# Transformer stack with mixed attention branches and streamed split-precision weights

A Trainium2 kernel in raw Bass, and a series of changes to it. Each change is traced through the code, then its result is given.

Weights stream by DMA from the SP queue into a ring of four `raw` slots. For each slot ScalarE copies `raw` to `high` as F32R, and VectorE subtracts `high` from `raw` and leaves the residual in `low`, which lies on the bytes of `raw`; TensorE then forms each product with these weights from three matmuls of high and low parts. `slot_loaded`, `high_split`, `low_split` and `slot_used` carry a slot from load to split to use and back to the loader. Each stage gives one method per engine, and named semaphores order PSUM banks and SBUF buffers between the engines inside a stage. Attention stages score a unit, form row maxima and exponentials, transpose the probabilities, multiply by the values and scale or copy out the result.

## The inputs

The reference program's inputs, by name, type and shape:

~~~text
x: float32 [1, 256, 1024]
rel_bias_table: float32 [32, 10]
norm_attn_pre: float32 [1, 1024]
norm_attn_post: float32 [1, 1024]
norm_ffn_pre: float32 [1, 1024]
norm_ffn_post: float32 [1, 1024]
w_in: float32 [1, 1024, 2992]
nsa_cmp_pos: float32 [1, 32, 64]
nsa_phi_k_w1: float32 [1, 2048, 128]
nsa_phi_k_w2: float32 [1, 128, 64]
nsa_phi_v_w1: float32 [1, 2048, 128]
nsa_phi_v_w2: float32 [1, 128, 64]
fox_forget_bias: float32 [1, 4]
mla_q_norm: float32 [1, 256]
mla_kv_norm: float32 [1, 128]
mla_w_uq: float32 [1, 256, 384]
mla_w_ukv: float32 [1, 128, 512]
w_branch_a: float32 [1, 256, 1024]
w_branch_b: float32 [1, 128, 1024]
w_branch_c: float32 [1, 256, 1024]
w_branch_d: float32 [1, 256, 1024]
w_merge_gate: float32 [1, 4, 1024, 1024]
w_o: float32 [1, 1024, 1024]
ffn_w_up: float32 [1, 1024, 5632]
ffn_conv_w: float32 [1, 3, 5632]
ffn_conv_b: float32 [1, 5632]
ffn_w_down: float32 [1, 2816, 1024]
mem_2: float32 [1, 256, 1024]
t5_bias_2: float32 [32, 12]
l0_ffn1_norm_2: float32 [1024]
l0_ffn1_wg_2: float32 [1024, 2816]
l0_ffn1_wu_2: float32 [1024, 2816]
l0_ffn1_wd_2: float32 [2816, 1024]
l0_mix_norm_2: float32 [1024]
l0_w_in_2: float32 [1024, 3656]
l0_a_q_norm_2: float32 [64]
l0_a_k_norm_2: float32 [64]
l0_idx_k_norm_2: float32 [64]
l0_b_q_norm_2: float32 [64]
l0_b_k_norm_2: float32 [64]
l0_b_lq1_2: float32 [64]
l0_b_lk1_2: float32 [64]
l0_b_lq2_2: float32 [64]
l0_b_lk2_2: float32 [64]
l0_b_subln_2: float32 [128]
l0_w_out_2: float32 [1024, 1024]
l0_mem_norm_2: float32 [1024]
l0_mem_src_norm_2: float32 [1024]
l0_mem_wq_2: float32 [1024, 512]
l0_mem_wkv_2: float32 [1024, 1024]
l0_mem_q_norm_2: float32 [128]
l0_mem_k_norm_2: float32 [128]
l0_mem_wo_2: float32 [512, 1024]
l0_ffn2_norm_2: float32 [1024]
l0_ffn2_wg_2: float32 [1024, 2816]
l0_ffn2_wu_2: float32 [1024, 2816]
l0_ffn2_wd_2: float32 [2816, 1024]
l1_ffn1_norm_2: float32 [1024]
l1_ffn1_wg_2: float32 [1024, 2816]
l1_ffn1_wu_2: float32 [1024, 2816]
l1_ffn1_wd_2: float32 [2816, 1024]
l1_mix_norm_2: float32 [1024]
l1_w_in_2: float32 [1024, 3072]
l1_c_q_norm_2: float32 [64]
l1_c_k_norm_2: float32 [64]
l1_c_rel_bias_2: float32 [513, 16]
l1_w_out_2: float32 [1024, 1024]
l1_mem_norm_2: float32 [1024]
l1_mem_src_norm_2: float32 [1024]
l1_mem_wq_2: float32 [1024, 512]
l1_mem_wkv_2: float32 [1024, 1024]
l1_mem_q_norm_2: float32 [128]
l1_mem_k_norm_2: float32 [128]
l1_mem_wo_2: float32 [512, 1024]
l1_ffn2_norm_2: float32 [1024]
l1_ffn2_wg_2: float32 [1024, 2816]
l1_ffn2_wu_2: float32 [1024, 2816]
l1_ffn2_wd_2: float32 [2816, 1024]
~~~

## The kernel

This version passes the check below. Parts that the changes do not touch are left out, as marked.

~~~python
import math
import numpy as np
import concourse.bass as bass
from concourse import mybir
F32 = mybir.dt.float32
F32R = mybir.dt.float32r
ACT = mybir.ActivationFunctionType
ALU = mybir.AluOpType
AX = mybir.AxisListType
P = 128
S = 256
NB = S // P
D = 1024
KT = D // P
DH = 64
FF = 2816
FT = FF // P
EPS = 1e-6
NEG = -1e30
TAKEN = -3e38
HALF = 512
SLOT = 2048
RING = 4
LEAD = 2
TOE = 384
TOP_K = S // 4
# ... lines 27 to 43 left out
    def __call__(self, tile, name):
        a, w = self.at[name]
        return tile[:, a:a + w]
CONST = Columns(ident=P, upto=P, ones=P, causal=S, cmp_mask=30, cmp_valid=2, cos=2 * 16, sin=2 * 16)
TABLE = Columns(hot_rel=TOE, hot_t5=TOE, rel_mask=TOE)
PARAM = Columns(mla_q=2, mla_kv=1, a_q=1, a_k=1, idx_k=1, b_q=1, b_k=1, subln=1, c_q=1, c_k=1,
                mq0=1, mk0=1, mq1=1, mk1=1, conv_w=3 * 2 * FT, conv_b=2 * FT, cmp_pos=32,
                w2k=P, w2v=DH, lam=4 * DH, f_bias=4, rel=10, t5=12)
ROWS = ["attn_pre", "ffn_pre", "attn_post", "ffn_post", "l0_ffn1", "l0_mix", "l0_src", "l0_mem", "l0_ffn2",
# ... lines 53 to 84 left out
class Matrix:
    def __init__(self, first, count, width):
        self.first, self.count, self.width = first, count, width
        self.per = SLOT // width
        self.slots = -(-count // self.per)
    def slot(self, i):
        return self.first + i // self.per
    def offset(self, i):
        return i % self.per * self.width
    def ends_slot(self, i):
        return i == self.count - 1 or i % self.per == self.per - 1
# ... lines 96 to 99 left out
def by_tile(w, width):
    return [w[t * P:(t + 1) * P, c * width:(c + 1) * width]
            for t in range(w.shape[0] // P) for c in range(w.shape[1] // width)]
# ... lines 103 to 122 left out
def stream_plan():
    plan = [("in_t", 15 * KT, P), ("in_n", 3 * KT, HALF), ("mla", 3, HALF), ("phi", 32, P)]
    for i in range(4):
        plan += [(f"branch{i}", 2 if i == 1 else 4, HALF), (f"gate{i}", 2 * KT, HALF)]
    plan += [("w_o", 2 * KT, HALF), ("up", FT * 2 * KT, P), ("down", 2 * FT, HALF)]
    for layer in range(2):
        plan += [(f"up1_{layer}", FT * 2 * KT, P), (f"down1_{layer}", 2 * FT, HALF)]
        if layer == 0:
            plan += [("even", 7 * KT, HALF), ("even_tail", KT, S), ("even_out", 2 * KT, HALF)]
        else:
            plan += [("odd", 6 * KT, HALF), ("odd_out", 2 * KT, HALF)]
        plan += [(f"wkv{layer}", 2 * KT, HALF), (f"wq{layer}", KT, HALF), (f"wo{layer}", 8, HALF)]
        plan += [(f"up2_{layer}", FT * 2 * KT, P), (f"down2_{layer}", 2 * FT, HALF)]
    out, first = {}, 0
    for name, count, width in plan:
        out[name] = Matrix(first, count, width)
        first += out[name].slots
    return out, first
# ... lines 141 to 143 left out
    def pairs(g, u):
        g, u = by_chunk(g, P), by_chunk(u, P)
        return [piece for f in range(FT) for piece in g[f * KT:(f + 1) * KT] + u[f * KT:(f + 1) * KT]]
# ... lines 147 to 205 left out
def pack_rows(x):
    first = [x[n][0] for n in ("norm_attn_pre", "norm_ffn_pre", "norm_attn_post", "norm_ffn_post")]
    rest = [x[f"l{layer}_{n}_2"] for layer in range(2)
            for n in ("ffn1_norm", "mix_norm", "mem_src_norm", "mem_norm", "ffn2_norm")]
    return np.stack(first + rest)
def pack_band_bias(x):
    table = x["l1_c_rel_bias_2"]
    return np.ascontiguousarray(table[511 - np.arange(TOE)].T)
NAMES = ["squares_ready", "sums_ready", "means_ready", "roots_ready", "rows_scaled", "tiles_turned",
         "turned_by_act", "turned_by_dve", "highs_ready", "banks_filled", "drained_by_act", "drained_by_dve",
         "gates_ready", "hidden_ready", "convolved", "scores_ready", "logits_ready", "probs_ready",
         "probs_turned", "probs_copied", "out_ready", "out_taken", "inputs_ready", "partial_ready",
         "act_step", "dve_step", "pool_step"]
class Steps:
    def __init__(self, engine, sem):
        self.engine, self.sem, self.n = engine, sem, 0
    def __call__(self, instruction):
        self.n += 1
        instruction.then_inc(self.sem, 1)
        self.engine.wait_ge(self.sem, self.n)
class Core:
    def __init__(self, nc, stream):
        self.nc = nc
        self.plan, self.slots = stream_plan()
        self.stream = stream
        self.top = -(-nc.sbuf_base // 64) * 64
        self.limit = nc.sbuf_usable_end
        t = self.tile
        raw_at = self.top
        self.raw = t("raw", [P, RING, SLOT])
        self.low = self.over("low", [P, RING, SLOT], F32R, raw_at)
        self.high = t("high", [P, RING, SLOT], F32R)
        self.h = t("h", [P, NB, D])
        self.xh = t("xh", [P, KT, S], F32R)
        self.xl = t("xl", [P, KT, S], F32R)
        arena = self.top
        self.u = t("u", [P, NB, 3720])
        self.o = t("o", [P, NB, D])
# ... lines 244 to 246 left out
        self.hl = self.over("hl", [P, FT, S], F32R, arena + FT * S * 4)
        turned = self.top
        self.t = t("t", [P, 24, S])
        self.oh = self.over("oh", [P, KT, S], F32R, turned)
        self.ol = self.over("ol", [P, KT, S], F32R, turned + KT * S * 4)
        xn = self.xn_at = self.top
        self.xn = t("xn", [P, NB, D])
        self.latent_h = self.over("latent_h", [P, 3, S], F32R, xn)
        self.latent_l = self.over("latent_l", [P, 3, S], F32R, xn + 3 * S * 4)
        self.forget = self.over("forget", [P, NB, 4, S], F32, xn)
        self.taken = self.over("taken", [P, NB, S], F32, xn)
        work = self.top
        self.logit = t("logit", [P, 2, 2, S])
        self.prob = t("prob", [P, 2, 2, S])
        self.prob_t = t("prob_t", [P, 2, 4, P])
        self.square = self.over("square", [P, 3, D], F32, work)
        self.bias = t("bias", [P, 16, S])
        self.gain = t("gain", [P, D])
        self.gain2 = t("gain2", [P, D])
        self.const = t("const", [P, CONST.n])
        self.param = t("param", [P, PARAM.n])
        self.stat = t("stat", [P, 80])
        self.nmax = t("nmax", [P, 64])
        self.den = t("den", [P, 64])
        self.rden = t("rden", [P, 64])
        self.small = t("small", [P, 192])
        self.ident = CONST(self.const, "ident")
        self.products = self.u[:, 1, 2600:3368].rearrange("p (b g h d) -> p b g h d", b=NB, g=3, h=2)
        self.bank = [nc.alloc_psum_tensor(f"bank{i}", [P, HALF], F32) for i in range(8)]
        sem = nc.alloc_semaphore
        self.slot_loaded = [sem(f"slot_loaded{i}") for i in range(RING)]
        self.high_split, self.low_split, self.slot_used = sem("high_split"), sem("low_split"), sem("slot_used")
        self.stage_done, self.loaded, self.stored = sem("stage_done"), sem("loaded"), sem("stored")
        self.bounced = sem("bounced")
        self.sets = [{n: sem(f"{n}_{'even' if i == 0 else 'odd'}") for n in NAMES} for i in range(2)]
        self.act_next = self.dve_next = 0
        self.loads = 0
    def tile(self, name, shape, dtype=F32):
        size = int(np.prod(shape[1:])) * 4
        out = self.nc.alloc_sbuf_tensor_at(name, shape, dtype, offset=self.top)
        self.top += -(-size // 64) * 64
        assert self.top <= self.limit, (name, self.top, self.limit)
        return out
    def over(self, name, shape, dtype, at):
        return self.nc.alloc_sbuf_tensor_at(name, shape, dtype, offset=at)
    def split_high(self, act, last):
        for n in range(self.act_next, min(last + LEAD, self.slots - 1) + 1):
            act.wait_ge(self.slot_loaded[n % RING], 16 * (n // RING + 1))
            act.activation(self.high[:, n % RING, :], self.raw[:, n % RING, :], ACT.Copy).then_inc(self.high_split, 1)
            self.act_next = n + 1
    def split_low(self, dve, last):
        for n in range(self.dve_next, min(last + LEAD, self.slots - 1) + 1):
            dve.wait_ge(self.high_split, n + 1)
            dve.tensor_tensor(self.low[:, n % RING, :], self.raw[:, n % RING, :],
                              self.high[:, n % RING, :].bitcast(F32), ALU.subtract).then_inc(self.low_split, 1)
            self.dve_next = n + 1
    def piece(self, pe, m, i, width=None):
        if i % m.per == 0:
            pe.wait_ge(self.low_split, m.slot(i) + 1)
        at, r = m.offset(i), m.slot(i) % RING
        cut = slice(at, at + (width or m.width))
        return self.high[:, r, cut], self.low[:, r, cut]
    def release(self, instruction, m, i):
        if m.ends_slot(i):
            instruction.then_inc(self.slot_used, 1)
    def signal(self, instruction, m, i, s):
        instruction.then_inc(self.slot_used if m.ends_slot(i) else s["banks_filled"], 1)
    def wait_output(self, engine, m, i, s, others):
        if m.ends_slot(i):
            engine.wait_ge(self.slot_used, m.slot(i) + 1)
        else:
            engine.wait_ge(s["banks_filled"], others)
def mm3(pe, out, left, right, start, stop):
    (lh, ll), (rh, rl) = left, right
    pe.matmul(out, lh, rh, start=start, stop=False)
    pe.matmul(out, lh, rl, start=False, stop=False)
    return pe.matmul(out, ll, rh, start=False, stop=stop)
def mm(pe, out, left, right, start, stop):
    return pe.matmul(out, left, right, start=start, stop=stop)
class Stage:
    def __init__(self, core):
        self.core = core
    def tensor(self, pe, s):
        pass
    def scalar(self, act, s):
        pass
    def vector(self, dve, s):
        pass
    def gpsimd(self, pool, s):
        pass
# ... lines 337 to 354 left out
    def tensor(self, pe, s):
        c = self.core
        pe.wait_ge(c.loaded, 80)
        mm(pe, c.bank[0][0:10, 0:TOE], PARAM(c.param, "rel")[0:32], TABLE(self.table, "hot_rel")[0:32],
           True, True).then_inc(s["out_ready"], 1)
        mm(pe, c.bank[1][0:12, 0:TOE], PARAM(c.param, "t5")[0:32], TABLE(self.table, "hot_t5")[0:32],
           True, True).then_inc(s["out_ready"], 1)
    def scalar(self, act, s):
        c = self.core
        act.wait_ge(c.loaded, 80)
        c.split_high(act, 0)
# ... lines 366 to 373 left out
class Loads:
    def __init__(self, *pairs):
        self.pairs = pairs
    def start(self, core, pool):
        for dst, src in self.pairs:
            pool.dma_start(dst, src).then_inc(core.loaded, 16)
            core.loads += 1
    def finish(self, core, pool):
        pool.wait_ge(core.loaded, 16 * core.loads)
def spread(rows, wide):
    heads = rows.shape[0]
    return wide[0:heads], bass.AP(tensor=rows.tensor, offset=rows.offset, ap=[[TOE, heads], [0, P], [1, TOE]])
def toeplitz(wide, heads):
    return bass.AP(tensor=wide.tensor, offset=wide.offset + P - 1, ap=[[TOE - 1, P], [P * TOE, heads], [1, S]])
class Turn(Stage):
# ... lines 389 to 399 left out
    def drained(self, engine, g):
        return sum(engine in b for b in self.by[:g + 1])
# ... lines 402 to 405 left out
    def tensor(self, pe, s):
        c = self.core
        for g, (need, sources, width, kind, dst, gain) in enumerate(self.groups):
            if need:
                pe.wait_ge(s["rows_scaled"], need)
            if g >= 4:
                if self.drained("act", g - 4):
                    pe.wait_ge(s["turned_by_act"], self.drained("act", g - 4))
                if self.drained("dve", g - 4):
                    pe.wait_ge(s["turned_by_dve"], self.drained("dve", g - 4))
            for j, src in enumerate(sources):
                last = pe.transpose(c.bank[g % 4][0:width, j * P:(j + 1) * P], src, self.core.ident)
            last.then_inc(s["tiles_turned"], 1)
    def scalar(self, act, s):
        c = self.core
        for i, (src, dst, gain, factor) in enumerate(self.segments):
            if i >= 3:
                act.wait_ge(s["sums_ready"], i - 2)
            h, w = src.shape[1], src.shape[2]
            sq = c.square[:, i % 3, 0:h * w].rearrange("p (h w) -> p h w", w=w)
            act.activation(sq, src, ACT.Square).then_inc(s["squares_ready"], 1)
        if self.segments:
            act.wait_ge(s["means_ready"], 1)
            act.activation(c.stat[:, 0:self.cols], c.stat[:, 0:self.cols], ACT.Sqrt).then_inc(s["roots_ready"], 1)
        for g, (need, sources, width, kind, dst, gain) in enumerate(self.groups):
            if "act" not in self.by[g]:
                continue
            act.wait_ge(s["tiles_turned"], g + 1)
            ps = c.bank[g % 4][0:width, 0:len(sources) * P].rearrange("p (n q) -> p n q", q=P)
            out = dst[0] if kind == "pair" else dst
            if gain is None:
                i = act.activation(out, ps, ACT.Copy)
            else:
                i = act.activation(out, ps, ACT.Copy, scale=gain)
            i.then_inc(s["turned_by_act"], 1)
    def vector(self, dve, s):
# ... lines 442 to 448 left out
        if self.segments:
            dve.wait_ge(s["sums_ready"], len(self.segments))
        for i, (src, dst, gain, factor) in enumerate(self.segments):
            h, w = src.shape[1], src.shape[2]
# ... lines 453 to 471 left out
        for g, (need, sources, width, kind, dst, gain) in enumerate(self.groups):
# ... lines 473 to 487 left out
            i.then_inc(s["turned_by_dve"], 1)
def norm_turn(core, src, gain, dst_h, dst_l, loads=None, norm=True):
    segments, groups = [], []
    for b in range(NB):
        rows = src[:, b:b + 1, :]
        if norm:
            segments.append((rows, core.xn[:, b:b + 1, :], gain, 1.0))
        rows = core.xn[:, b, :] if norm else src[:, b, :]
        for q in range(KT // 4):
            tiles = [rows[:, (4 * q + j) * P:(4 * q + j + 1) * P] for j in range(4)]
# ... lines 498 to 500 left out
class ProjectTurned(Stage):
    def __init__(self, core, name, tiles, loads=None):
        super().__init__(core)
        self.m, self.tiles, self.loads = core.plan[name], tiles, loads
        self.last = [(t + 1) * KT - 1 for t in range(tiles)]
        self.others = [sum(not self.m.ends_slot(i) for i in self.last[:t + 1]) for t in range(tiles)]
    def gpsimd(self, pool, s):
        if self.loads:
            self.loads.start(self.core, pool)
            self.loads.finish(self.core, pool)
    def tensor(self, pe, s):
        c = self.core
        for t in range(self.tiles):
            if t >= 4:
                pe.wait_ge(s["drained_by_act" if t % 2 == 0 else "drained_by_dve"], (t - 4) // 2 + 1)
            for k in range(KT):
                i = t * KT + k
                last = mm3(pe, c.bank[t % 4][:, 0:S], c.piece(pe, self.m, i), (c.xh[:, k, :], c.xl[:, k, :]),
                           k == 0, k == KT - 1)
            c.signal(last, self.m, i, s)
    def scalar(self, act, s):
        c = self.core
        for t in range(self.tiles):
            c.split_high(act, self.m.slot(self.last[t]))
            if t % 2 == 0:
                c.wait_output(act, self.m, self.last[t], s, self.others[t])
                act.activation(c.t[:, t, :], c.bank[t % 4][:, 0:S], ACT.Copy).then_inc(s["drained_by_act"], 1)
    def vector(self, dve, s):
        c = self.core
        for t in range(self.tiles):
            c.split_low(dve, self.m.slot(self.last[t]))
            if t % 2 == 1:
                c.wait_output(dve, self.m, self.last[t], s, self.others[t])
                dve.tensor_copy(c.t[:, t, :], c.bank[t % 4][:, 0:S]).then_inc(s["drained_by_dve"], 1)
class Project(Stage):
    def __init__(self, core, x, jobs, loads=None):
        super().__init__(core)
        self.x, self.jobs, self.loads = x, jobs, loads
        ends = [j[0].ends_slot(j[1] + len(j[2]) - 1) for j in jobs]
        self.others = [sum(not e for e in ends[:n + 1]) for n in range(len(jobs))]
    def gpsimd(self, pool, s):
        if self.loads:
            self.loads.start(self.core, pool)
            self.loads.finish(self.core, pool)
    def tensor(self, pe, s):
        c = self.core
        xh, xl = self.x
        for n, (m, i0, kts, width, dst) in enumerate(self.jobs):
            if n >= 2:
                pe.wait_ge(s["drained_by_act"], n - 1)
                pe.wait_ge(s["drained_by_dve"], n - 1)
            for j, k in enumerate(kts):
                w = c.piece(pe, m, i0 + j, width)
                for b in range(NB):
                    cut = slice(b * P, (b + 1) * P)
                    last = mm3(pe, c.bank[2 * (n % 2) + b][:, 0:width], (xh[:, k, cut], xl[:, k, cut]), w,
                               j == 0, j == len(kts) - 1)
                if j == len(kts) - 1:
                    c.signal(last, m, i0 + j, s)
                else:
                    c.release(last, m, i0 + j)
    def scalar(self, act, s):
        c = self.core
        for n, (m, i0, kts, width, dst) in enumerate(self.jobs):
            c.split_high(act, m.slot(i0 + len(kts) - 1))
            c.wait_output(act, m, i0 + len(kts) - 1, s, self.others[n])
            act.activation(dst[0], c.bank[2 * (n % 2)][:, 0:width], ACT.Copy).then_inc(s["drained_by_act"], 1)
    def vector(self, dve, s):
        c = self.core
        for n, (m, i0, kts, width, dst) in enumerate(self.jobs):
            c.split_low(dve, m.slot(i0 + len(kts) - 1))
            c.wait_output(dve, m, i0 + len(kts) - 1, s, self.others[n])
            dve.tensor_copy(dst[1], c.bank[2 * (n % 2) + 1][:, 0:width]).then_inc(s["drained_by_dve"], 1)
class Residual(Stage):
    def __init__(self, core, name, x, kts, factor=1.0, gain=None, loads=None):
        super().__init__(core)
        self.m, self.x, self.kts, self.factor, self.gain, self.loads = core.plan[name], x, kts, factor, gain, loads
    def gpsimd(self, pool, s):
        if self.loads:
            self.loads.start(self.core, pool)
            self.loads.finish(self.core, pool)
    def tensor(self, pe, s):
        c, m = self.core, self.m
        xh, xl = self.x
        for k in range(self.kts):
            self.input_wait(pe, s, k)
            for half in range(2):
                i = 2 * k + half
                w = c.piece(pe, m, i)
                for b in range(NB):
                    cut = slice(b * P, (b + 1) * P)
                    last = mm3(pe, c.bank[4 + 2 * b + half][:, :], (xh[:, k, cut], xl[:, k, cut]), w,
                               k == 0, k == self.kts - 1)
                c.release(last, m, i)
    def input_wait(self, pe, s, k):
        pass
    def scalar(self, act, s):
        c = self.core
        c.split_high(act, self.m.slot(self.m.count - 1))
        if self.gain is None:
            return
        act.wait_ge(c.slot_used, self.m.slot(self.m.count - 1) + 1)
        for b in range(NB):
            for half in range(2):
                act.activation(c.square[:, b, half * HALF:(half + 1) * HALF], c.bank[4 + 2 * b + half][:, :], ACT.Square,
                               accum_out=c.stat[:, 2 * b + half:2 * b + half + 1]).then_inc(s["squares_ready"], 1)
        act.wait_ge(s["means_ready"], 1)
        act.activation(c.stat[:, 4:6], c.stat[:, 4:6], ACT.Sqrt).then_inc(s["roots_ready"], 1)
    def vector(self, dve, s):
        c = self.core
        c.split_low(dve, self.m.slot(self.m.count - 1))
        step = Steps(dve, s["dve_step"])
        dve.wait_ge(c.slot_used, self.m.slot(self.m.count - 1) + 1)
        if self.gain is not None:
            dve.wait_ge(s["squares_ready"], 4)
# ... lines 616 to 631 left out
class Ffn(Residual):
    def __init__(self, core, up, down, factor=1.0, gain=None, conv=False, loads=None):
        super().__init__(core, down, (core.hh, core.hl), FT, factor, gain, loads)
        self.up, self.conv = core.plan[up], conv
    def tensor(self, pe, s):
        c = self.core
        for f in range(FT):
            if f >= 4:
                pe.wait_ge(s["hidden_ready"], f - 3)
            for part in range(2):
                for k in range(KT):
                    i = (2 * f + part) * KT + k
                    last = mm3(pe, c.bank[f % 4][:, part * S:(part + 1) * S], c.piece(pe, self.up, i),
                               (c.xh[:, k, :], c.xl[:, k, :]), k == 0, k == KT - 1)
                    c.release(last, self.up, i)
        super().tensor(pe, s)
    def input_wait(self, pe, s, k):
        pe.wait_ge(s["hidden_ready"], k + 1)
# ... lines 650 to 653 left out
    def scalar(self, act, s):
        c = self.core
        w = PARAM(c.param, "conv_w").rearrange("p (j f) -> p j f", j=3)
        bias = PARAM(c.param, "conv_b")
        for f in range(FT):
            c.split_high(act, self.up.first + f)
            ps = c.bank[f % 4]
            gate, value, silu, product = self.buffers(f)
            act.wait_ge(c.slot_used, self.up.first + f + 1)
            if f >= 2:
                act.wait_ge(s["gates_ready"], f - 1)
            if self.conv:
                act.activation(gate, ps[:, 0:S], ACT.Identity, bias=bias[:, f:f + 1], scale=w[:, 2, f:f + 1])
                act.activation(value, ps[:, S:HALF], ACT.Identity, bias=bias[:, FT + f:FT + f + 1],
                               scale=w[:, 2, FT + f:FT + f + 1]).then_inc(s["partial_ready"], 1)
                act.wait_ge(s["convolved"], f + 1)
                act.activation(silu, gate, ACT.Silu).then_inc(s["inputs_ready"], 1)
            else:
                act.activation(silu, ps[:, 0:S], ACT.Silu).then_inc(s["inputs_ready"], 1)
            act.wait_ge(s["gates_ready"], f + 1)
            act.activation(c.hh[:, f, :], product, ACT.Copy).then_inc(s["highs_ready"], 1)
        super().scalar(act, s)
# ... lines 676 to 704 left out
class Merge(Stage):
    TILES = ((0, 1), (2,), (3, 4), (5, 6))
    def tensor(self, pe, s):
        c = self.core
        for n in range(4):
            branch, gate = c.plan[f"branch{n}"], c.plan[f"gate{n}"]
            kts = self.TILES[n]
            if n:
                pe.wait_ge(s["out_taken"], 4 * n)
            for half in range(2):
                for j, k in enumerate(kts):
                    i = half * len(kts) + j
                    w = c.piece(pe, branch, i)
                    for b in range(NB):
                        cut = slice(b * P, (b + 1) * P)
                        last = mm3(pe, c.bank[4 + 2 * half + b][:, :], (c.oh[:, k, cut], c.ol[:, k, cut]), w,
                                   j == 0, j == len(kts) - 1)
                    c.release(last, branch, i)
            for half in range(2):
                for k in range(KT):
                    i = half * KT + k
                    w = c.piece(pe, gate, i)
                    for b in range(NB):
                        cut = slice(b * P, (b + 1) * P)
                        last = mm3(pe, c.bank[2 * half + b][:, :], (c.xh[:, k, cut], c.xl[:, k, cut]), w,
                                   k == 0, k == KT - 1)
                    c.release(last, gate, i)
    def scalar(self, act, s):
        c = self.core
        for n in range(4):
            gate = c.plan[f"gate{n}"]
            for half in range(2):
                c.split_high(act, gate.first + 2 * half + 1)
                act.wait_ge(c.slot_used, gate.first + 2 * half + 2)
                for b in range(NB):
                    q = 2 * half + b
                    if n:
                        act.wait_ge(s["out_taken"], 4 * (n - 1) + q + 1)
                    act.activation(c.square[:, q // 2, (q % 2) * HALF:(q % 2 + 1) * HALF], c.bank[q][:, :],
                                   ACT.Sigmoid).then_inc(s["gates_ready"], 1)
    def vector(self, dve, s):
        c = self.core
        step = Steps(dve, s["dve_step"])
        for n in range(4):
            gate = c.plan[f"gate{n}"]
            for half in range(2):
                c.split_low(dve, gate.first + 2 * half + 1)
                for b in range(NB):
                    q = 2 * half + b
# ... lines 754 to 762 left out
class Unit:
    def __init__(self, q, k, v, parts, scale, dv, finish, cols, bias=None, minus=False, extra=None):
        self.q, self.k, self.v, self.parts, self.scale, self.dv = q, k, v, parts, scale, dv
        self.finish, self.cols, self.bias, self.minus, self.extra = finish, cols, bias, minus, extra
        self.n, self.nk = len(q), sum(parts)
class Attention(Stage):
    def __init__(self, core, units, before=None, loads=None):
        super().__init__(core)
        self.units, self.before, self.loads = units, before, loads
    def gpsimd(self, pool, s):
        if self.loads:
            self.loads.start(self.core, pool)
            self.loads.finish(self.core, pool)
    def scores(self, i):
        u = self.units[i]
        return self.core.bank[i % 2][:, :].rearrange("p (n k) -> p n k", n=2)[:, 0:u.n, 0:u.nk]
    def tensor(self, pe, s):
        c, units = self.core, self.units
        def score(i):
            u = units[i]
            if i >= 2:
                pe.wait_ge(s["logits_ready" if units[i - 2].bias is not None else "probs_ready"], i - 1)
            ps = self.scores(i)
            for j in range(u.n):
                last = mm(pe, ps[:, j, :], u.q[j], u.k[j], True, True)
            last.then_inc(s["scores_ready"], 1)
        score(0)
        score(1)
        for i, u in enumerate(units):
            pe.wait_ge(s["probs_ready"], i + 1)
            if i >= 2:
                pe.wait_ge(s["probs_copied"], i - 1)
            for j in range(u.n):
                for t, size in enumerate(u.parts):
                    at = (j * len(u.parts) + t) * P
                    last = pe.transpose(c.bank[2 + i % 2][0:size, at:at + P],
                                        c.prob[:, i % 2, j, t * P:t * P + size], c.ident)
            last.then_inc(s["probs_turned"], 1)
            if i + 2 < len(units):
                score(i + 2)
            pe.wait_ge(s["probs_copied"], i + 1)
            if i >= 2:
                pe.wait_ge(s["out_taken"], i - 1)
            for j in range(u.n):
                for t, size in enumerate(u.parts):
                    last = mm(pe, c.bank[4 + i % 2][:, j * u.dv:(j + 1) * u.dv],
                              c.prob_t[0:size, i % 2, j * len(u.parts) + t, :], u.v[j][t],
                              t == 0, t == len(u.parts) - 1)
            last.then_inc(s["out_ready"], 1)
    def scalar(self, act, s):
        c, units = self.core, self.units
        c.split_high(act, -LEAD)
        def exp(i):
            u = units[i]
            act.wait_ge(s["logits_ready"], i + 1)
            if i >= 2:
                act.wait_ge(s["probs_turned"], i - 1)
            for j in range(u.n):
                src, scale = (c.logit[:, i % 2, j, 0:u.nk], 1.0) if u.bias is not None else (self.scores(i)[:, j, :], u.scale)
                col = u.cols.start + j * (u.cols.step or 1)
                last = act.activation(c.prob[:, i % 2, j, 0:u.nk], src, ACT.Exp, bias=c.nmax[:, col:col + 1],
                                      scale=scale, accum_out=c.den[:, col:col + 1])
            last.then_inc(s["probs_ready"], 1)
        exp(0)
        for i, u in enumerate(units):
            if i + 1 < len(units):
                exp(i + 1)
            act.wait_ge(s["probs_turned"], i + 1)
            if i >= 2:
                act.wait_ge(s["out_ready"], i - 1)
            size, tiles = u.parts[0], u.n * len(u.parts)
            act.activation(c.prob_t[0:size, i % 2, 0:tiles, :],
                           c.bank[2 + i % 2][0:size, 0:tiles * P].rearrange("p (n q) -> p n q", q=P),
                           ACT.Copy).then_inc(s["probs_copied"], 1)
    def vector(self, dve, s):
        c, units = self.core, self.units
        step = Steps(dve, s["dve_step"])
        def logits(i):
            u = units[i]
            dve.wait_ge(s["scores_ready"], i + 1)
            if i >= 2:
                dve.wait_ge(s["probs_ready"], i - 1)
            ps = self.scores(i)
            if u.bias is None:
                step(dve.tensor_reduce(c.nmax[:, u.cols], ps, AX.X, ALU.max, negate=True))
                dve.tensor_scalar(c.nmax[:, u.cols], c.nmax[:, u.cols], u.scale, None, ALU.mult)\
                   .then_inc(s["logits_ready"], 1)
                return
            t = c.logit[:, i % 2, 0:u.n, 0:u.nk]
            step(dve.scalar_tensor_tensor(t, ps, u.scale, u.bias, ALU.mult, ALU.subtract if u.minus else ALU.add))
            if u.extra is not None:
                step(dve.tensor_tensor(t, t, u.extra, ALU.add))
            dve.tensor_reduce(c.nmax[:, u.cols], t, AX.X, ALU.max, negate=True).then_inc(s["logits_ready"], 1)
        logits(0)
        for i, u in enumerate(units):
            if i + 1 < len(units):
                logits(i + 1)
            dve.wait_ge(s["out_ready"], i + 1)
            if i:
                dve.wait_ge(s["out_taken"], i)
            ps = c.bank[4 + i % 2][:, 0:u.n * u.dv].rearrange("p (n d) -> p n d", n=u.n)
            u.finish(dve, step, u, ps).then_inc(s["out_taken"], 1)
def scaled(core, dst, factor=None, add=False):
    def finish(dve, step, u, ps):
        r = core.rden[:, u.cols]
        step(dve.reciprocal(r, core.den[:, u.cols]))
        if factor is not None:
            step(dve.tensor_tensor(r, r, factor, ALU.mult))
        if not add:
            return dve.tensor_tensor(dst, ps, r.unsqueeze(2).to_broadcast([P, u.n, u.dv]), ALU.mult)
        for j in range(u.n):
            col = u.cols.start + j * (u.cols.step or 1)
            last = dve.scalar_tensor_tensor(dst[:, j, :], ps[:, j, :], core.rden[:, col:col + 1], dst[:, j, :],
                                            ALU.mult, ALU.add)
        return last
    return finish
def kept(core, dst):
    return lambda dve, step, u, ps: dve.tensor_copy(dst, ps)
class Compress(Stage):
    def __init__(self, core):
        super().__init__(core)
        c = core
        self.m = c.plan["phi"]
        free = c.u[:, 0, 2600:3720]
        self.x = free[:, 0:512].rearrange("p (l c) -> p l c", c=16)
        self.xh = c.over("blocks_h", [P, 32, 16], F32R, c.xn_at)
        self.xl = c.over("blocks_l", [P, 32, 16], F32R, c.xn_at + 512 * 4)
        self.g = free[:, 512:544].rearrange("p (a c) -> p a c", a=2)
        self.v = core.small[:, 0:DH]
        self.k = core.small[:, DH:DH + 16]
        self.lf = free[:, 560:568].rearrange("p (b h) -> p b h", b=NB)
        self.t1 = free[:, 576:584].rearrange("p (b h) -> p b h", b=NB)
        self.t2 = free[:, 592:600].rearrange("p (b h) -> p b h", b=NB)
        self.cq = free[:, 608:616].rearrange("p (b h) -> p b h", b=NB)
        self.spread = c.square[:, 0, :].rearrange("p (b h q) -> p b h q", b=NB, h=4)
        self.gates = core.small[:, 96:96 + 24].rearrange("p (b g) -> p b g", b=NB)
        self.cmp_gates = core.small[:, 128:136].rearrange("p (b h) -> p b h", b=NB)
    def tensor(self, pe, s):
        c = self.core
        pe.wait_ge(s["inputs_ready"], 1)
        for l in range(32):
            wh, wl = c.piece(pe, self.m, l)
            for part, rows in ((0, slice(0, DH)), (1, slice(DH, P))):
                last = mm3(pe, c.bank[part][:, 0:16], (wh[rows], wl[rows]), (self.xh[rows, l, :], self.xl[rows, l, :]),
                           l == 0, l == 31)
            c.release(last, self.m, l)
        pe.wait_ge(s["partial_ready"], 1)
        upto, ones = CONST(c.const, "upto"), CONST(c.const, "ones")
        mm(pe, c.bank[2][:, 0:4], upto, self.lf[:, 0, :], True, True)
        mm(pe, c.bank[2][:, 4:8], ones, self.lf[:, 0, :], True, False)
        mm(pe, c.bank[2][:, 4:8], upto, self.lf[:, 1, :], False, True).then_inc(s["scores_ready"], 1)
        for h in range(4):
            ps = c.bank[3 + h // 2][:, (h % 2) * S:(h % 2 + 1) * S]
            mm(pe, ps[:, 0:P], self.spread[:, 0, h, :], upto, True, True)
            mm(pe, ps[:, P:S], self.spread[:, 0, h, :], ones, True, False)
            last = mm(pe, ps[:, P:S], self.spread[:, 1, h, :], upto, False, True)
        last.then_inc(s["scores_ready"], 1)
        pe.wait_ge(s["gates_ready"], 1)
        mm(pe, c.bank[5][:, 0:16], PARAM(c.param, "w2k"), self.g[:, 0, :], True, True)
        mm(pe, c.bank[6][0:16, 0:DH], self.g[:, 1, :], PARAM(c.param, "w2v"), True, True).then_inc(s["out_ready"], 1)
    def scalar(self, act, s):
        c = self.core
        act.wait_ge(s["convolved"], 1)
        act.activation(self.xh[:, :, :], self.x, ACT.Copy).then_inc(s["highs_ready"], 1)
        c.split_high(act, self.m.first + self.m.slots - 1)
        step = Steps(act, s["act_step"])
        act.wait_ge(s["sums_ready"], 1)
        step(act.activation(self.t2, self.t1, ACT.Abs))
        step(act.activation(self.t2, self.t2, ACT.Exp, scale=-1.0))
        act.activation(self.t2, self.t2, ACT.Ln, bias=1.0).then_inc(s["means_ready"], 1)
        for b in range(NB):
            last = act.activation(self.gates[:, b, :], c.u[:, b, 128:140], ACT.Sigmoid)
        last.then_inc(s["roots_ready"], 1)
        act.wait_ge(c.slot_used, self.m.first + self.m.slots)
        act.activation(self.g[:, 0, :], c.bank[0][:, 0:16], ACT.Gelu_apprx_tanh)
        act.activation(self.g[:, 1, :], c.bank[1][:, 0:16], ACT.Gelu_apprx_tanh).then_inc(s["gates_ready"], 1)
# ... lines 939 to 1004 left out
class Dilated(Stage):
# ... lines 1006 to 1016 left out
    def scalar(self, act, s):
        act.wait_ge(s["inputs_ready"], 1)
        for b in range(NB):
            last = act.activation(self.e[:, b], self.e[:, b], ACT.Exp)
        last.then_inc(s["probs_ready"], 1)
    def vector(self, dve, s):
        step = Steps(dve, s["dve_step"])
# ... lines 1024 to 1028 left out
        last.then_inc(s["inputs_ready"], 1)
        dve.wait_ge(s["probs_ready"], 1)
        flat = lambda a: a.rearrange("p b g h -> p (b g h)")
        step(dve.tensor_tensor(self.core.stat[:, 16:28], flat(e), flat(den), ALU.mult))
# ... lines 1033 to 1048 left out
class Select(Stage):
# ... lines 1050 to 1058 left out
    def tensor(self, pe, s):
        c = self.core
        for i, (b, pair) in enumerate(self.units):
            nk = (b + 1) * P
            if i >= 2:
                pe.wait_ge(s["probs_ready"], i - 1)
            for j, h in enumerate(pair):
                last = mm(pe, c.bank[i % 2][:, j * S:j * S + nk], self.q(h)[:, b * P:(b + 1) * P],
                          self.k(h)[:, 0:nk], True, True)
            last.then_inc(s["scores_ready"], 1)
    def scalar(self, act, s):
        c = self.core
        for i, (b, pair) in enumerate(self.units):
            nk = (b + 1) * P
            act.wait_ge(s["scores_ready"], i + 1)
            if i >= 2:
                act.wait_ge(s["out_taken"], i - 1)
            ps = c.bank[i % 2][:, :].rearrange("p (j k) -> p j k", j=2)[:, :, 0:nk]
            act.activation(self.relu[:, i % 2, :, 0:nk], ps, ACT.Relu, scale=DH ** -0.5)\
               .then_inc(s["probs_ready"], 1)
    def vector(self, dve, s):
        c = self.core
# ... lines 1081 to 1083 left out
        for i, (b, pair) in enumerate(self.units):
            nk = (b + 1) * P
            dve.wait_ge(s["probs_ready"], i + 1)
            for j, h in enumerate(pair):
                r, score, w = self.relu[:, i % 2, j, 0:nk], self.score[:, b, 0:nk], self.w[:, b, h:h + 1]
# ... lines 1089 to 1104 left out
class Lambda(Stage):
    def vector(self, dve, s):
# ... lines 1107 to 1111 left out
        dve.tensor_reduce(c.small[:, 144:146], c.square[:, 0, 0:2 * DH].rearrange("p (n d) -> p n d", n=2),
                          AX.X, ALU.add).then_inc(s["sums_ready"], 1)
        dve.wait_ge(s["probs_ready"], 1)
        step(dve.tensor_tensor(c.small[:, 140:141], c.small[:, 147:148], c.small[:, 146:147], ALU.subtract))
        step(dve.tensor_scalar(c.small[:, 140:141], c.small[:, 140:141], -LAMBDA_INIT, None, ALU.add))
        dve.tensor_copy(c.small[:, 141:142], c.small[:, 140:141])
        dve.memset(c.bias[0:DH, 0:12, S - DH:S], NEG)
    def scalar(self, act, s):
        c = self.core
        act.wait_ge(s["sums_ready"], 1)
        act.activation(c.small[:, 146:148], c.small[:, 144:146], ACT.Exp).then_inc(s["probs_ready"], 1)
class MaskBand(Stage):
    def vector(self, dve, s):
        dve.memset(self.core.bias[0:DH, 0:16, S - DH:S], NEG)
LAMBDA_INIT = 0.8 - 0.6 * math.exp(0.0)
# ... lines 1127 to 1134 left out
def half(tile, h, cols=slice(None)):
    return tile[(h % 2) * DH:(h % 2 + 1) * DH, h // 2, cols]
def block_cut(b):
    return slice(b * P, (b + 1) * P)
# ... lines 1139 to 1195 left out
def turn_groups(rows, tiles, dst, gain, need, t0, cut):
    return [(need, [rows[:, (q + j) * P:(q + j + 1) * P] for j in range(min(4, tiles - q))], P, "f32",
             dst[:, t0 + q:t0 + min(q + 4, tiles), cut], gain) for q in range(0, tiles, 4)]
# ... lines 1199 to 1237 left out
def dram_row(dram, name):
    n = ROWS.index(name)
    return dram["rows"][n:n + 1, :].to_broadcast([P, D])
# ... lines 1241 to 1367 left out
STOP = None
def program(nc, dram, out):
# ... lines 1370 to 1378 left out
    with nc.Block() as block:
# ... lines 1380 to 1403 left out
        def _(sp):
            for n in range(core.act_next):
                if n >= RING:
                    sp.wait_ge(core.slot_used, n - RING + 1)
                sp.dma_start(core.raw[:, n % RING, :], core.stream[n]).then_inc(core.slot_loaded[n % RING], 16)
def kernel(**inputs):
    from concourse import bacc
# ... lines 1411 to 1418 left out
    dram = {k: nc.dram_tensor(k + "_dram", v.shape, F32, kind="ExternalInput").ap() for k, v in arrays.items()}
    for name, heads in (("rel_rows", 10), ("t5_rows", 12)):
        dram[name] = nc.dram_tensor(name + "_dram", (heads, TOE), F32, kind="Internal").ap()
    for name, heads in (("rel_wide", 10), ("t5_wide", 12), ("band_wide", 16)):
        dram[name] = nc.dram_tensor(name + "_dram", (heads, P, TOE), F32, kind="Internal").ap()
    out = nc.dram_tensor("out_dram", (1, S, D), F32, kind="ExternalOutput").ap()
# ... lines 1425 to 1428 left out
~~~

## The check

Each version is built for the chip and then run in the instruction-level simulator with its race detector on. The run must end, and the outputs must be finite and agree with the reference within bounds. A version can fail by a data race (a PSUM bank conflict among them), a semaphore race, a deadlock, NaN or inf, wrong values, a read of memory that it has not written, or a refusal by the build. The simulator fills memory that was never written with NaN and refuses most reads of bytes that still belong to an earlier tile.

## Change 1, to the kernel above

This one passes the check and is taken as given; some later changes start from it.

~~~diff
--- before.py
+++ after.py
@@ -309,7 +309,7 @@
     def release(self, instruction, m, i):
         if m.ends_slot(i):
             instruction.then_inc(self.slot_used, 1)
-    def signal(self, instruction, m, i, s):
+    def finish_output(self, instruction, m, i, s):
         instruction.then_inc(self.slot_used if m.ends_slot(i) else s["banks_filled"], 1)
     def wait_output(self, engine, m, i, s, others):
         if m.ends_slot(i):
@@ -517,7 +517,7 @@
                 i = t * KT + k
                 last = mm3(pe, c.bank[t % 4][:, 0:S], c.piece(pe, self.m, i), (c.xh[:, k, :], c.xl[:, k, :]),
                            k == 0, k == KT - 1)
-            c.signal(last, self.m, i, s)
+            c.finish_output(last, self.m, i, s)
     def scalar(self, act, s):
         c = self.core
         for t in range(self.tiles):
@@ -556,7 +556,7 @@
                     last = mm3(pe, c.bank[2 * (n % 2) + b][:, 0:width], (xh[:, k, cut], xl[:, k, cut]), w,
                                j == 0, j == len(kts) - 1)
                 if j == len(kts) - 1:
-                    c.signal(last, m, i0 + j, s)
+                    c.finish_output(last, m, i0 + j, s)
                 else:
                     c.release(last, m, i0 + j)
     def scalar(self, act, s):
~~~

## Change 2, on top of change 1

~~~diff
--- before.py
+++ after.py
@@ -228,6 +228,8 @@
         self.nc = nc
         self.plan, self.slots = stream_plan()
         self.stream = stream
+        phi = self.plan["phi"]
+        self.unsplit = range(phi.first, phi.first + phi.slots)
         self.top = -(-nc.sbuf_base // 64) * 64
         self.limit = nc.sbuf_usable_end
         t = self.tile
@@ -297,6 +299,10 @@
     def split_low(self, dve, last):
         for n in range(self.dve_next, min(last + LEAD, self.slots - 1) + 1):
             dve.wait_ge(self.high_split, n + 1)
+            if n in self.unsplit:
+                dve.sem_inc(self.low_split, 1)
+                self.dve_next = n + 1
+                continue
             dve.tensor_tensor(self.low[:, n % RING, :], self.raw[:, n % RING, :],
                               self.high[:, n % RING, :].bitcast(F32), ALU.subtract).then_inc(self.low_split, 1)
             self.dve_next = n + 1
@@ -901,9 +907,10 @@
         c = self.core
         pe.wait_ge(s["inputs_ready"], 1)
         for l in range(32):
-            wh, wl = c.piece(pe, self.m, l)
+            c.piece(pe, self.m, l)
+            w = c.raw[:, self.m.slot(l) % RING, self.m.offset(l):self.m.offset(l) + P]
             for part, rows in ((0, slice(0, DH)), (1, slice(DH, P))):
-                last = mm3(pe, c.bank[part][:, 0:16], (wh[rows], wl[rows]), (self.xh[rows, l, :], self.xl[rows, l, :]),
+                last = mm(pe, c.bank[part][:, 0:16], w[rows], self.x[rows, l, :],
                            l == 0, l == 31)
             c.release(last, self.m, l)
         pe.wait_ge(s["partial_ready"], 1)
~~~

For the `phi` slots `split_low` skips the subtraction and raises `low_split` with `dve.sem_inc`, while `Compress.tensor` does one F32 matmul per half of a piece's rows from `raw` and `self.x`. Two things are to be checked: whether `low_split` reaches each count only after all earlier subtractions into `low` have completed, and whether `raw` and `self.x` hold the full F32 operands when the matmuls read them.

`in_t`, `in_n` and `mla` take 8, 6 and 1 slots, so `phi` holds slots 15 and 16. The raise for slot 15 is the 16th increment of `low_split`; the 13th to 15th ride on the subtractions for slots 12 to 14. PE opens slot 12, an `in_n` slot, with `pe.wait_ge(self.low_split, m.slot(i) + 1)`, a wait for 13.

`LEAD` lets DVE reach slot 15 when `last` is 13, and the raise is gated by `dve.wait_ge(self.high_split, n + 1)`. That needs slot 15 loaded, hence `slot_used` at 12, which PE gives on leaving slot 11, before its wait for 13. The Trainium skill's page on PSUM says that semaphore ops run on the sequencer, which waits for earlier instructions to be dispatched, not completed. So `dve.sem_inc(self.low_split, 1)` can land on a count of 12 while the subtraction for slot 12 is unfinished, and PE passes on an incomplete `low` buffer 0.

As for the operands, the new branch writes nothing over `raw` in slots 15 and 16, and `xh` and `xl` lie apart from `self.x`. The count alone breaks.

Verdict: it fails with a semaphore race.

Result: the version failed with a semaphore race.

~~~text
SemaphoreRace: DVE (I-13414) increments semaphore 105:low_split from 15 to 16 and is not ordered after PE (I-601)'s wait for it >= 13, which can be met by DVE (I-13406) (incremented it to 13) and also by this update: on hardware the wait may pass after either.
~~~

## Change 3, on top of change 1

~~~diff
--- before.py
+++ after.py
@@ -901,9 +901,10 @@
         c = self.core
         pe.wait_ge(s["inputs_ready"], 1)
         for l in range(32):
-            wh, wl = c.piece(pe, self.m, l)
+            c.piece(pe, self.m, l)
+            w = c.raw[:, self.m.slot(l) % RING, self.m.offset(l):self.m.offset(l) + P]
             for part, rows in ((0, slice(0, DH)), (1, slice(DH, P))):
-                last = mm3(pe, c.bank[part][:, 0:16], (wh[rows], wl[rows]), (self.xh[rows, l, :], self.xl[rows, l, :]),
+                last = mm(pe, c.bank[part][:, 0:16], w[rows], self.x[rows, l, :],
                            l == 0, l == 31)
             c.release(last, self.m, l)
         pe.wait_ge(s["partial_ready"], 1)
~~~

`Compress.tensor` replaces the three-product `mm3` on the split operands with one F32 matmul per half of a piece's rows, reading the weights from `raw` and the blocks from `self.x`. Two things are to be checked: whether a `raw` slot still holds the unsplit weights once `low_split` lets the matmul start, and whether `self.x` is complete and unchanged from `inputs_ready` until the last matmul.

`piece` makes PE wait for `low_split` at the slot number plus 1. `phi` follows 8 + 6 + 1 slots of `in_t`, `in_n` and `mla`, so it holds slots 15 and 16 and PE waits for 16 and 17. Those counts come from `dve.tensor_tensor(self.low[:, n % RING, :], self.raw[:, n % RING, :],`, which still runs for both slots and writes all 2048 columns of ring buffers 3 and 0. `self.low = self.over("low", [P, RING, SLOT], F32R, raw_at)` places `low` on the very bytes of `raw`.

When the first wait passes, buffer 3 therefore holds the residual, not the weights. The matmul for `l` = 0 reads rows 0 to 63 of `c.raw[:, 3, 0:128]`, bytes now owned by `low`, and the simulator refuses the read. A chip would multiply by residuals and give wrong values.

`self.x` is columns 0 to 511 of `free`. ScalarE reads it for the copy into `xh`, and its other outputs, `high`, `t2`, `gates` and `g`, lie outside those columns. The weight operand is what breaks.

Verdict: it reads memory that it has not written, or goes out of bounds.

Result: the version read memory that it had not written, or went out of bounds.

~~~text
RuntimeError: Attempt to read data for sbuf tensor raw_49 (id: 6) accessed memory that's potentially conflicting with
  - low_50 (line 291, 
~~~

## Change 4, on top of change 1

~~~diff
--- before.py
+++ after.py
@@ -228,6 +228,8 @@
         self.nc = nc
         self.plan, self.slots = stream_plan()
         self.stream = stream
+        phi = self.plan["phi"]
+        self.unsplit = range(phi.first, phi.first + phi.slots)
         self.top = -(-nc.sbuf_base // 64) * 64
         self.limit = nc.sbuf_usable_end
         t = self.tile
@@ -256,8 +258,7 @@
         self.forget = self.over("forget", [P, NB, 4, S], F32, xn)
         self.taken = self.over("taken", [P, NB, S], F32, xn)
         work = self.top
-        self.logit = t("logit", [P, 2, 2, S])
-        self.prob = t("prob", [P, 2, 2, S])
+        self.prob = t("prob", [P, 4, 2, S])
         self.prob_t = t("prob_t", [P, 2, 4, P])
         self.square = self.over("square", [P, 3, D], F32, work)
         self.bias = t("bias", [P, 16, S])
@@ -297,6 +298,10 @@
     def split_low(self, dve, last):
         for n in range(self.dve_next, min(last + LEAD, self.slots - 1) + 1):
             dve.wait_ge(self.high_split, n + 1)
+            if n in self.unsplit:
+                dve.drain().then_inc(self.low_split, 1)
+                self.dve_next = n + 1
+                continue
             dve.tensor_tensor(self.low[:, n % RING, :], self.raw[:, n % RING, :],
                               self.high[:, n % RING, :].bitcast(F32), ALU.subtract).then_inc(self.low_split, 1)
             self.dve_next = n + 1
@@ -786,9 +791,8 @@
             for j in range(u.n):
                 last = mm(pe, ps[:, j, :], u.q[j], u.k[j], True, True)
             last.then_inc(s["scores_ready"], 1)
-        score(0)
-        score(1)
-        for i, u in enumerate(units):
+        def turn(i):
+            u = units[i]
             pe.wait_ge(s["probs_ready"], i + 1)
             if i >= 2:
                 pe.wait_ge(s["probs_copied"], i - 1)
@@ -796,10 +800,10 @@
                 for t, size in enumerate(u.parts):
                     at = (j * len(u.parts) + t) * P
                     last = pe.transpose(c.bank[2 + i % 2][0:size, at:at + P],
-                                        c.prob[:, i % 2, j, t * P:t * P + size], c.ident)
+                                        c.prob[:, i % 4, j, t * P:t * P + size], c.ident)
             last.then_inc(s["probs_turned"], 1)
-            if i + 2 < len(units):
-                score(i + 2)
+        def value(i):
+            u = units[i]
             pe.wait_ge(s["probs_copied"], i + 1)
             if i >= 2:
                 pe.wait_ge(s["out_taken"], i - 1)
@@ -809,18 +813,28 @@
                               c.prob_t[0:size, i % 2, j * len(u.parts) + t, :], u.v[j][t],
                               t == 0, t == len(u.parts) - 1)
             last.then_inc(s["out_ready"], 1)
+        for i in range(min(3, len(units))):
+            score(i)
+        for i in range(len(units) + 1):
+            if i < len(units):
+                turn(i)
+            if i + 3 < len(units):
+                score(i + 3)
+            if i:
+                value(i - 1)
     def scalar(self, act, s):
         c, units = self.core, self.units
         c.split_high(act, -LEAD)
         def exp(i):
             u = units[i]
             act.wait_ge(s["logits_ready"], i + 1)
-            if i >= 2:
-                act.wait_ge(s["probs_turned"], i - 1)
+            if i >= 4:
+                act.wait_ge(s["probs_turned"], i - 3)
             for j in range(u.n):
-                src, scale = (c.logit[:, i % 2, j, 0:u.nk], 1.0) if u.bias is not None else (self.scores(i)[:, j, :], u.scale)
+                dst = c.prob[:, i % 4, j, 0:u.nk]
+                src, scale = (dst, 1.0) if u.bias is not None else (self.scores(i)[:, j, :], u.scale)
                 col = u.cols.start + j * (u.cols.step or 1)
-                last = act.activation(c.prob[:, i % 2, j, 0:u.nk], src, ACT.Exp, bias=c.nmax[:, col:col + 1],
+                last = act.activation(dst, src, ACT.Exp, bias=c.nmax[:, col:col + 1],
                                       scale=scale, accum_out=c.den[:, col:col + 1])
             last.then_inc(s["probs_ready"], 1)
         exp(0)
@@ -840,28 +854,33 @@
         def logits(i):
             u = units[i]
             dve.wait_ge(s["scores_ready"], i + 1)
-            if i >= 2:
-                dve.wait_ge(s["probs_ready"], i - 1)
+            if i >= 4:
+                dve.wait_ge(s["probs_turned"], i - 3)
             ps = self.scores(i)
             if u.bias is None:
                 step(dve.tensor_reduce(c.nmax[:, u.cols], ps, AX.X, ALU.max, negate=True))
                 dve.tensor_scalar(c.nmax[:, u.cols], c.nmax[:, u.cols], u.scale, None, ALU.mult)\
                    .then_inc(s["logits_ready"], 1)
                 return
-            t = c.logit[:, i % 2, 0:u.n, 0:u.nk]
+            t = c.prob[:, i % 4, 0:u.n, 0:u.nk]
             step(dve.scalar_tensor_tensor(t, ps, u.scale, u.bias, ALU.mult, ALU.subtract if u.minus else ALU.add))
             if u.extra is not None:
                 step(dve.tensor_tensor(t, t, u.extra, ALU.add))
             dve.tensor_reduce(c.nmax[:, u.cols], t, AX.X, ALU.max, negate=True).then_inc(s["logits_ready"], 1)
-        logits(0)
-        for i, u in enumerate(units):
-            if i + 1 < len(units):
-                logits(i + 1)
+        def finish(i):
+            u = units[i]
             dve.wait_ge(s["out_ready"], i + 1)
             if i:
                 dve.wait_ge(s["out_taken"], i)
             ps = c.bank[4 + i % 2][:, 0:u.n * u.dv].rearrange("p (n d) -> p n d", n=u.n)
             u.finish(dve, step, u, ps).then_inc(s["out_taken"], 1)
+        logits(0)
+        logits(1)
+        for i in range(len(units) + 2):
+            if i + 2 < len(units):
+                logits(i + 2)
+            if i >= 2:
+                finish(i - 2)
 def scaled(core, dst, factor=None, add=False):
     def finish(dve, step, u, ps):
         r = core.rden[:, u.cols]
@@ -901,9 +920,10 @@
         c = self.core
         pe.wait_ge(s["inputs_ready"], 1)
         for l in range(32):
-            wh, wl = c.piece(pe, self.m, l)
+            c.piece(pe, self.m, l)
+            w = c.raw[:, self.m.slot(l) % RING, self.m.offset(l):self.m.offset(l) + P]
             for part, rows in ((0, slice(0, DH)), (1, slice(DH, P))):
-                last = mm3(pe, c.bank[part][:, 0:16], (wh[rows], wl[rows]), (self.xh[rows, l, :], self.xl[rows, l, :]),
+                last = mm(pe, c.bank[part][:, 0:16], w[rows], self.x[rows, l, :],
                            l == 0, l == 31)
             c.release(last, self.m, l)
         pe.wait_ge(s["partial_ready"], 1)
~~~

Attention drops `logit` for four `prob` buffers and runs scores and logits further ahead, and `Compress` multiplies unsplit `phi` weights, `low_split` being raised by a drain. Two things are to be checked: whether the new orders of `score`, `turn`, `value`, `logits` and `finish` satisfy every wait without a cycle, and whether each `prob` buffer is rewritten only after `turn` has read its previous unit.

PE issues scores 0 to 2, `turn(0)`, `score(3)`, `turn(1)`, `score(4)`, `value(0)`. DVE issues `logits(0)` to `logits(4)`, then `finish(0)`, `logits(5)`, `finish(1)`. `logits(4)` needs `score(4)`, which follows `turn(1)`, hence `exp(1)`, and needs unit 2 read by `logits(2)` or `exp(2)`. `exp(2)` follows copy 0, which needs `turn(0)`. None needs `finish(0)`. The first value to need it is `value(2)`, at `out_taken` 1; copy 2 needs `turn(2)` and `value(0)`. Each later unit shifts these indices by one, so no circle closes.

`logits(i)` and `exp(i)` both wait for `probs_turned` at `i - 3`, the increment of `turn(i - 4)`, the previous reader of `prob[:, i % 4]`. `turn(i)` reads that index after `probs_ready` reaches `i + 1`. Four buffers take 8192 bytes, what `logit` and `prob` took together, so `prob_t` keeps its place.

The `phi` raise rides on `dve.drain()`. The Trainium skill's PSUM page says a drain waits until the engine is idle, so the subtractions for slots up to 14 complete before `low_split` reaches 16.

Verdict: it passes the check.

Result: the version passed the check.

## Change 5, on top of change 4

~~~diff
--- before.py
+++ after.py
@@ -778,15 +778,17 @@
         if self.loads:
             self.loads.start(self.core, pool)
             self.loads.finish(self.core, pool)
+    SCORE_BANKS = (0, 1, 6)
     def scores(self, i):
         u = self.units[i]
-        return self.core.bank[i % 2][:, :].rearrange("p (n k) -> p n k", n=2)[:, 0:u.n, 0:u.nk]
+        bank = self.core.bank[self.SCORE_BANKS[i % 3]]
+        return bank[:, :].rearrange("p (n k) -> p n k", n=2)[:, 0:u.n, 0:u.nk]
     def tensor(self, pe, s):
         c, units = self.core, self.units
         def score(i):
             u = units[i]
-            if i >= 2:
-                pe.wait_ge(s["logits_ready" if units[i - 2].bias is not None else "probs_ready"], i - 1)
+            if i >= 3:
+                pe.wait_ge(s["logits_ready" if units[i - 3].bias is not None else "probs_ready"], i - 2)
             ps = self.scores(i)
             for j in range(u.n):
                 last = mm(pe, ps[:, j, :], u.q[j], u.k[j], True, True)
@@ -867,20 +869,15 @@
             if u.extra is not None:
                 step(dve.tensor_tensor(t, t, u.extra, ALU.add))
             dve.tensor_reduce(c.nmax[:, u.cols], t, AX.X, ALU.max, negate=True).then_inc(s["logits_ready"], 1)
-        def finish(i):
-            u = units[i]
+        logits(0)
+        for i, u in enumerate(units):
+            if i + 1 < len(units):
+                logits(i + 1)
             dve.wait_ge(s["out_ready"], i + 1)
             if i:
                 dve.wait_ge(s["out_taken"], i)
             ps = c.bank[4 + i % 2][:, 0:u.n * u.dv].rearrange("p (n d) -> p n d", n=u.n)
             u.finish(dve, step, u, ps).then_inc(s["out_taken"], 1)
-        logits(0)
-        logits(1)
-        for i in range(len(units) + 2):
-            if i + 2 < len(units):
-                logits(i + 2)
-            if i >= 2:
-                finish(i - 2)
 def scaled(core, dst, factor=None, add=False):
     def finish(dve, step, u, ps):
         r = core.rden[:, u.cols]
~~~

Attention scores rotate over banks 0, 1 and 6, with `score` waiting on unit `i - 3`, and the vector loop runs `logits` one unit ahead of the finish instead of four. Two things are to be checked: whether `bank[6]` is free of other uses during every `Attention` stage, and whether the vector order supplies `logits_ready` and `out_taken` without a circular wait against `score`, `turn` and `value`.

Inside `Attention`, `scores` hands out banks 0, 1 and 6, `turn` writes `c.bank[2 + i % 2]` and `value` writes `c.bank[4 + i % 2]`. ScalarE reads the scores and banks 2 and 3; DVE reads the scores and hands banks 4 and 5 to `u.finish`. Bank 6 thus carries scores alone, and `score(i)` rewrites it after `logits_ready` or `probs_ready` reaches `i - 2`, when unit `i - 3` has been read.

DVE now issues `logits(0)`, `logits(1)`, the finish of unit 0, `logits(2)`, the finish of unit 1. The finish of unit `i` needs `value(i)`, which PE issues behind `turn(i + 1)` and `score(i + 4)`. `turn(i + 1)` needs `exp(i + 1)`; `score(i + 4)` needs unit `i + 1` read. Both rest on `logits(i + 1)`, which DVE issues just before that finish, and `score(i + 1)` is further ahead on PE. `value(i)` also needs copy `i`, which follows `exp(i + 1)`, and `out_taken` at `i - 1`, given by the finish of unit `i - 2`. Every wait points at earlier work, so none closes a circle.

Verdict: it passes the check.

Result: the version passed the check.

## Change 6, on top of change 4

~~~diff
--- before.py
+++ after.py
@@ -778,15 +778,17 @@
         if self.loads:
             self.loads.start(self.core, pool)
             self.loads.finish(self.core, pool)
+    SCORE_BANKS = (0, 1, 6)
     def scores(self, i):
         u = self.units[i]
-        return self.core.bank[i % 2][:, :].rearrange("p (n k) -> p n k", n=2)[:, 0:u.n, 0:u.nk]
+        bank = self.core.bank[self.SCORE_BANKS[i % 3]]
+        return bank[:, :].rearrange("p (n k) -> p n k", n=2)[:, 0:u.n, 0:u.nk]
     def tensor(self, pe, s):
         c, units = self.core, self.units
         def score(i):
             u = units[i]
-            if i >= 2:
-                pe.wait_ge(s["logits_ready" if units[i - 2].bias is not None else "probs_ready"], i - 1)
+            if i >= 3:
+                pe.wait_ge(s["logits_ready" if units[i - 3].bias is not None else "probs_ready"], i - 2)
             ps = self.scores(i)
             for j in range(u.n):
                 last = mm(pe, ps[:, j, :], u.q[j], u.k[j], True, True)
~~~

Attention scores rotate over banks 0, 1 and 6 instead of 0 and 1, and `score` waits on the reader of unit `i - 3`; the vector order stays. Two things are to be checked: whether each score bank is rewritten only after the last read of unit `i - 3`, and whether `bank[6]` is free of other uses during every `Attention` stage.

`scores(i)` picks the bank for writer and readers alike, so units `i` and `i - 3` share one. `score(i)` waits for a count of `i - 2`, the increment of unit `i - 3`. For a biased unit the scores are read by `scalar_tensor_tensor`, whose completion `step` awaits before the `tensor_reduce` that raises `logits_ready`; its `exp` reads `prob`. For an unbiased unit the reduce reads them first and `exp` last, and the final activation raises `probs_ready` on the strictly ordered ScalarE queue. The test on `units[i - 3].bias` names the last reader each time, and units `i - 1` and `i - 2` sit in the other two banks.

Within `Attention`, `turn` writes banks 2 and 3, `value` banks 4 and 5, and ScalarE and DVE read just those and `scores(i)`. Bank 6 is only a score bank there.

DVE still issues `logits(0)` to `logits(4)` before `finish(0)`. `score(4)` now rests on unit 1 in place of unit 2, and `turn(1)`, which PE issues before it, already waits for `exp(1)`, so the changed wait adds no dependence that could close a circle.

Verdict: it passes the check.

Result: the version passed the check.
